# A change to a kernel

A Trainium2 kernel in raw Bass. Each change is traced through the code before it is run; then its result is given, and at the end why.

## The inputs

From the reference program:

~~~python
D_MODEL = 2048
BATCH = 1
SEQ = 256
DEPTH = 2
HEAD_DIM = 128
N_HEADS = D_MODEL // HEAD_DIM
D_MIX = N_HEADS * HEAD_DIM
FOX_HEADS = N_HEADS // 2
NSA_HEADS = N_HEADS - FOX_HEADS
NSA_KV_HEADS = 2
NSA_GROUP = NSA_HEADS // NSA_KV_HEADS
CMP_BLOCK = 32
CMP_STRIDE = 16
SEL_BLOCK = 64
SEL_TOPK = 16
WINDOW = 512
Q_BLOCK = 128
SEL_Q_CHUNK = 16
D_FF = 5632
CONV_WIDTH = 3
ROPE_THETA = 10000.0
FORGET_BIAS_INIT = 3.0
FORCE_BONUS = 1000.0
NEG_INF = -1e30
TINY = 1e-30
EPS = 1e-6
D_IN = 3 * FOX_HEADS * HEAD_DIM + FOX_HEADS + NSA_HEADS * HEAD_DIM + 6 * NSA_KV_HEADS * HEAD_DIM + 3 * NSA_HEADS
kernel_name = "hymba_fox_nsa_convffn_adaln"
_drawn_inputs = setup_inputs
def setup_inputs(seed: int = 0) -> dict:
    key = jax.random.key(seed)
    ks = jax.random.split(key, 20)
    f32 = jnp.float32
    nrm = lambda k, shape, sc: jax.random.normal(k, shape, f32) * sc
    L, D, HD = DEPTH, D_MODEL, HEAD_DIM
    return {
        "x": nrm(ks[0], (BATCH, SEQ, D), 1.0),
        "c": nrm(ks[1], (BATCH, D), 1.0),
        "attn_norm_g": 1.0 + nrm(ks[2], (L, D), 0.01),
        "ffn_norm_g": 1.0 + nrm(ks[3], (L, D), 0.01),
        "w_ada": nrm(ks[4], (L, D, 6 * D), 0.5 * D ** -0.5),
        "b_ada": nrm(ks[5], (L, 6 * D), 0.01),
        "w_in": nrm(ks[6], (L, D, D_IN), D ** -0.5),
        "b_fgate": FORGET_BIAS_INIT + nrm(ks[7], (L, FOX_HEADS), 0.5),
        "cmp_pos_k": nrm(ks[8], (L, CMP_BLOCK, HD), 0.02),
        "cmp_pos_v": nrm(ks[9], (L, CMP_BLOCK, HD), 0.02),
        "w_cmp1_k": nrm(ks[10], (L, CMP_BLOCK * HD, HD), (CMP_BLOCK * HD) ** -0.5),
        "w_cmp2_k": nrm(ks[11], (L, HD, HD), HD ** -0.5),
        "w_cmp1_v": nrm(ks[12], (L, CMP_BLOCK * HD, HD), (CMP_BLOCK * HD) ** -0.5),
        "w_cmp2_v": nrm(ks[13], (L, HD, HD), HD ** -0.5),
        "w_out": nrm(ks[14], (L, D_MIX, D), D_MIX ** -0.5),
        "w_up": nrm(ks[15], (L, D, 2 * D_FF), D ** -0.5),
        "conv_w": nrm(ks[16], (L, CONV_WIDTH, 2 * D_FF), CONV_WIDTH ** -0.5),
        "conv_b": nrm(ks[17], (L, 2 * D_FF), 0.01),
        "w_down": nrm(ks[18], (L, D_FF, D), D_FF ** -0.5),
        "final_norm_g": 1.0 + nrm(ks[19], (D,), 0.01),
    }
def setup_inputs(seed=0):
    import zlib
    import numpy as np
    out = dict(_drawn_inputs(seed))
    spreads = {}
    factors = {'attn_norm_g': 8.0,
     'ffn_norm_g': 8.0,
     'b_ada': 3.967,
     'cmp_pos_k': 8.0,
     'cmp_pos_v': 30.48,
     'conv_b': 8.0,
     'final_norm_g': 34.213}
    for name, (base, spread) in spreads.items():
        noise = np.random.default_rng([zlib.crc32(name.encode()), seed]).standard_normal(out[name].shape)
        drawn = base * np.exp(spread * noise) if base else spread * noise
        out[name] = __import__('jax').numpy.asarray(drawn.astype(out[name].dtype))
    for name, factor in factors.items():
        out[name] = (out[name] * factor).astype(out[name].dtype)
    return out
~~~

## The kernel

This version passes the check below. Parts that the changes do not touch are left out, as marked.

~~~python
from contextlib import ExitStack
import numpy as np
import concourse.bass as bass
from concourse import mybir
ALU = mybir.AluOpType
ACT = mybir.ActivationFunctionType
AX = mybir.AxisListType
F32 = mybir.dt.float32
F32R = mybir.dt.float32r
P = 128
D = 2048
T = 256
TB = T // P
KT = D // P
DEPTH = 2
HD = 128
FOX = 8
NSA = 8
KV = 2
# ... lines 20 to 26 left out
NC = (T - CB) // CS + 1
# ... lines 28 to 33 left out
ZNQ = 3 * FOX
ZKC, ZVC, ZKS, ZVS, ZKW, ZVW = (ZNQ + NSA + KV * n for n in range(6))
ZT = ZNQ + NSA + 6 * KV
SLOTS = 4
ASLOTS = 4
HSLOTS = 2
BANKS = 4
# ... lines 41 to 53 left out
M_SHA, M_SCA, M_GA, M_SHF, M_SCF, M_GF = (KT * n for n in range(6))
# ... lines 55 to 87 left out
    def __init__(self, name, layer, iters, items, groups=0, ktiles=(), first_group=0, after=None, first_chunk=0):
        self.name, self.layer, self.iters, self.items = name, layer, iters, items
        self.groups, self.ktiles, self.first_group = groups, ktiles, first_group
        self.first_chunk = first_chunk
        self.after, self.hands_on = after, False
        if after:
            after.hands_on = True
        self.m_per = sum(x[0] == "M" for x in items)
# ... lines 96 to 99 left out
def weave(groups, steps, adas=()):
# ... lines 101 to 107 left out
def plan():
    four = (4, 4, 4, 4)
    down = (4,) * 8 + (3,) * 4
# ... lines 111 to 114 left out
    def add(name, layer, iters, items, **k):
# ... lines 116 to 120 left out
    for l in range(DEPTH):
        if l == 0:
            add("pre", l, 4, [("P", c, r) for c in range(2) for r in range(KT // 4)])
        nsaa = add("nsaa", l, 3, weave(1, 4, () if l else one), groups=1, ktiles=four)
# ... lines 125 to 129 left out
        nsab = add("nsab", l, 1, items, groups=2, ktiles=four, first_group=3, after=nsaa)
        foxa = add("foxa", l, 1, weave(2, 4, half), groups=2, ktiles=four, after=nsab)
        add("foxb", l, 4, weave(1, 4, heads), groups=1, ktiles=four, first_group=2, after=foxa)
        add("outn", l, 2, weave(2, 2), groups=2, ktiles=(4, 4))
        add("outf", l, 2, weave(2, 2, () if l else (3, 5, 3, 5)), groups=2, ktiles=(4, 4))
        up = add("up", l, 11, weave(2, 4, () if l else (1, 2, 2, 3, 1, 2, 2, 3)), groups=2, ktiles=four)
# ... lines 136 to 142 left out
        x.s0, x.m0, x.a0, x.b0, x.g0, x.r0 = s, m, a, b, g, r
# ... lines 144 to 159 left out
class Chain:
    def __init__(self, eng, sem):
        self.eng, self.sem, self.base, self.k, self.i, self.per = eng, sem, 0, 0, None, 0
    def __call__(self, ins):
# ... lines 164 to 166 left out
        self.eng.wait_ge(self.sem, at)
# ... lines 168 to 178 left out
def trunk(nc, xT, par, pos, consts, w_ada, w_in, w_cmp1_k, w_cmp1_v, w_cmp2_k, w_cmp2_v,
# ... lines 180 to 190 left out
    with ExitStack() as ctx:
# ... lines 192 to 200 left out
        x_sb = place("x_sb", [P, KT, T])
        hb = place("hb", [P, KT, 2 * T], F32R)
        whi = place("whi", [P, HSLOTS, 4, 512], F32R)
        ring = at[0]
        raw = place("raw", [P, SLOTS, 4, 512])
        wlo = place("wlo", [P, SLOTS, 4, 512], F32R, offset=ring)
        par_sb = place("par_sb", [P, V_N])
        mod = place("mod", [P, DEPTH * 6 * KT])
# ... lines 209 to 215 left out
        ub = place("ub", [P, 4, T + 2])
# ... lines 217 to 219 left out
        evb = place("evb", [P, BANKS, T], offset=scratch)
# ... lines 221 to 232 left out
        nrm = place("nrm", [P, KT, T], offset=arena)
# ... lines 234 to 239 left out
        wx = inside("wx", [P, KT, 32])
        wxlo = place("wxlo", [P, KT, 32], F32R, offset=wx_at)
        wxhi = inside("wxhi", [P, KT, 32], F32R)
# ... lines 243 to 275 left out
        ps = ctx.enter_context(nc.psum_tensor("ps", [P, 8, 512], F32))
        sem = {}
        def S(name):
            if name not in sem:
                sem[name] = ctx.enter_context(nc.semaphore(name))
            return sem[name]
        full = [S(f"slot_full{n}") for n in range(SLOTS)]
        ada_full = [S(f"ada_full{n}") for n in range(ASLOTS)]
        acol_ready, sq_added = S("acol_ready"), S("sq_added")
        x_loaded, par_loaded, ext_loaded = S("x_loaded"), S("par_loaded"), S("ext_loaded")
        stored = S("stored")
# ... lines 287 to 293 stand in the diff
        sq_ready, ss_ready, ssb_ready, var_ready, root_ready, t_ready, hh_ready, h_ready = (
            S(n) for n in ("sq_ready", "ss_ready", "ssb_ready", "var_ready", "root_ready", "t_ready",
                           "hh_ready", "h_ready"))
        hhi_ready = S("hhi_ready")
        x_done, cact_ready, ones_ready = S("x_done"), S("cact_ready"), S("ones_ready")
        dve_own, act_own, pool_own = S("dve_own"), S("act_own"), S("pool_own")
        xsq_ready, xhi_ready, xlo_ready, ext_sum, lg_ready, eg_ready, lf_ready, cum_ready, bias_ready = (
            S(n) for n in ("xsq_ready", "xhi_ready", "xlo_ready", "ext_sum", "lg_ready", "eg_ready", "lf_ready",
                           "cum_ready", "bias_ready"))
        xb_ready, gel_ready, cmp_ready, cmpc_ready, vsw_t, vsw_ready = (
            S(n) for n in ("xb_ready", "gel_ready", "cmp_ready", "cmpc_ready",
                           "vsw_t", "vsw_ready"))
        zero_ready, rope_ready, stage_ready, r_ready, s_ready, nb_ready, p_ready, pn_ready = (
            S(n) for n in ("zero_ready", "rope_ready", "stage_ready", "r_ready", "s_ready",
                           "nb_ready", "p_ready", "pn_ready"))
        pt_ready, ptc_ready, pv_ready, ohi_ready, o_done = (
            S(n) for n in ("pt_ready", "ptc_ready", "pv_ready", "ohi_ready", "o_done"))
        def modc(l, tile):
            return mod[:, l * 6 * KT + tile:l * 6 * KT + tile + 1]
        def flat(tile):
            return tile.rearrange("p o t -> p (o t)")
        def rows(w, k0, kn):
            return w[k0 * P:(k0 + kn) * P, :].rearrange("(k p) n -> p k n", p=P)
        def tiles_out(x, i=None):
            n = x.iters if i is None else i
            return n * (4 * x.groups) + (BANKS + 4 * x.g0)
# ... lines 320 to 323 left out
        def _(sp):
            def slot_wait(s, i, x):
                if s < SLOTS:
                    return
                who, counts = {"M": (w_used, nm), "W": (w1_used, nw), "P": (pre_used, na)}[kinds[s - SLOTS]]
# ... lines 329 to 334 left out
            def source(x, i, item):
# ... lines 336 to 340 left out
                if kind == "P":
                    return rows(w_ada, 4 * q, 4)[:, :, bass.ds(i * 1024 + g * 512, 512)]
                k0, kn = sum(x.ktiles[:q]), x.ktiles[q]
                if x.name in ("foxa", "foxb"):
                    return rows(w_in[l], k0, kn)[:, :, bass.ds(i * (512 * x.groups) + (x.first_group + g) * 512, 512)]
                if x.name in ("nsaa", "nsab"):
                    return rows(w_in[l], k0, kn)[:, :, bass.ds(i * 512 + ((x.first_group + g) * 512 + FF0 + FOX), 512)]
                if x.name in ("outn", "outf"):
# ... lines 349 to 353 left out
            def stream(x, i):
                for posn, item in enumerate(y for y in x.items if y[0] != "A"):
                    s = x.s0 + (i if isinstance(i, int) else 1) * x.r_per + posn
                    slot_wait(s, i, x)
                    slot = s % SLOTS
                    src = source(x, i, item)
                    if isinstance(src, list):
                        parts = [(raw[:, slot, :, v * 256:(v + 1) * 256], src[v]) for v in range(2)]
                    else:
                        n_rows = src.shape[1]
                        dst = raw[:, slot].rearrange("p k (j n) -> p (k j) n", n=P) if item[0] == "W" else raw[:, slot]
                        cut = (n_rows + 1) // 2
                        parts = [(dst[:, 0:cut], src[:, 0:cut]), (dst[:, cut:n_rows], src[:, cut:n_rows])]
                    for d_, s_ in parts:
                        sp.dma_start(d_, s_).then_inc(full[slot], 16)
            sp.dma_start(par_sb[:], par).then_inc(par_loaded, 16)
            for x in phases:
                stream(x, 0)
                if x.name == "pre":
                    sp.dma_start(x_sb[:], xT).then_inc(x_loaded, 16)
                if x.name == "nsaa":
# ... lines 375 to 381 left out
                    sp.dma_start(wx[:, :, 0:FOX], rows(w_in[l], 0, KT)[:, :, FF0:FF0 + FOX]).then_inc(ext_loaded, 16)
                    sp.dma_start(wx[:, :, FOX:32], rows(w_in[l], 0, KT)[:, :, NG0:D_IN]).then_inc(ext_loaded, 16)
# ... lines 384 to 391 left out
        def arrived(eng, x, i, posn):
            per, n = x.r_per // SLOTS, ring_pos(x, posn)
            eng.wait_ge(full[n % SLOTS], i * (32 * per) + 32 * (x.s0 // SLOTS + n // SLOTS + 1))
        def k_end(x, q):
            return sum(x.ktiles[:q + 1])
        def early_steps(x):
            if x.name not in ("nsaa", "outn", "outf", "up"):
                return []
            return [n for n, y in enumerate(x.items) if y[0] == "M"][:HSLOTS]
        def following(x):
            name, l = {"foxb": ("outn", x.layer), "outn": ("outf", x.layer), "outf": ("up", x.layer),
                       "down": ("nsaa", x.layer + 1)}.get(x.name, (None, 0))
            return phase(name, l) if name and l < DEPTH else None
        def ada_place(x, c):
            return (6, acc2) if x.name == "pre" and c == 1 else (7, acc)
        def m_pos(x, posn):
            return sum(y[0] == "M" for y in x.items[:posn])
        def m_index(x, i, posn):
# ... lines 410 to 415 stand in the diff
            pe.wait_ge(cact_ready, 1)
            def main_step(x, i, posn):
                _, g, q = x.items[posn]
                m = m_index(x, i, posn)
                slot, high = ring_pos(x, posn) % SLOTS, m_pos(x, posn) % HSLOTS
                pe.wait_ge(lo_ready, m + 1)
                if x.name == "outn":
                    pe.wait_ge(o_done, n_of(x.layer, NSA - 1 + q))
                elif x.name == "outf":
                    pe.wait_ge(o_done, n_of(x.layer, NSA + k_end(x, q)))
                if x.name in ("nsaa", "up"):
                    pe.wait_ge(h_ready, 4 * (2 * x.layer + (x.name == "up")) + q + 1)
                if x.name == "down":
                    pe.wait_ge(act_ready, 1 + FT // 2 * x.layer + (sum(x.ktiles[:q + 1]) + 1) // 2)
                first, last = q == 0, q == len(x.ktiles) - 1
                k0, kn = sum(x.ktiles[:q]), x.ktiles[q]
                rhs = {"down": actb, "outn": ob}.get(x.name, hb)
                for b in range(BANKS):
                    if first:
# ... lines 435 to 443 stand in the diff
                mm.then_inc(w_used, 1)
            def ada_total(x, i, posn, start=True):
                pe.wait_ge(ada_used, a_index(x, i, posn))
                if x.name == "foxa" and m_pos(x, posn) > 3:
                    pe.wait_ge(vsw_ready, x.layer + 1)
                elif x.name == "foxb" and not (isinstance(i, int) and i == 0):
                    pe.wait_ge(o_done, i * 2 + n_of(x.layer, 0))
                bank, sums = ada_place(x, x.items[posn - 1][1])
                for b in range(4):
                    mm = pe.matmul(ps[:, bank, b:b + 1], sums[:, b * P:(b + 1) * P], ones[:, 0:1],
                                   start=start, stop=start)
                if not start:
                    mm = pe.matmul(ps[:, bank, 0:4], ones[:], zeros[:], start=False, stop=True)
                mm.then_inc(ada_sum, 1)
            def ada_half(x, i, posn):
# ... lines 459 to 465 left out
                for b in range(4):
                    if b == 3:
                        pe.wait_ge(ada_used, a_index(x, i, posn + 1))
                    mm = pe.matmul(ps[:, bank, b:b + 1], raw[:, ring_pos(x, posn) % SLOTS, 3, b * P:(b + 1) * P],
                                   cact[:, 4 * r + 3:4 * r + 4], start=False, stop=False)
                mm.then_inc(pre_used, 1)
            def chunk_ends(x, posn):
                for n in range(posn + 1, len(x.items)):
                    if x.items[n][0] == "M":
                        return None
                    if x.items[n][0] == "A" and x.items[n][2] == KT - 1:
                        return n + 1
                return None
            def run(x, after_step=None):
                def body(i):
                    for posn, item in enumerate(x.items):
# ... lines 482 to 488 left out
                        elif item[0] == "P":
                            ada_half(x, i, posn)
                            if item[2] == KT // 4 - 1:
# ... lines 492 to 502 left out
            def norm(n):
                if n:
                    pe.wait_ge(sq_added, BANKS + KT * n)
# ... lines 506 to 510 left out
            def prelude(l, step):
                if step == 0:
                    pe.wait_ge(xlo_ready, l + 1)
                    for k in range(KT):
                        pe.matmul(ps[0:32, 5, :], wxhi[:, k, :], hb[:, k, :], start=k == 0, stop=False)
                        mm = pe.matmul(ps[0:32, 5, T:2 * T], wxlo[:, k, :], hb[:, k, 0:T], start=False, stop=k == KT - 1)
                    mm.then_inc(ext_sum, 1)
                elif step == 2:
                    pe.wait_ge(esum_ready, l + 1)
                    for tb in range(TB):
                        mm = pe.transpose(ps[:, 5, tb * 32:tb * 32 + 32], esum[0:32, tb * P:(tb + 1) * P],
                                          c_sb[0:32, C_ID:C_ID + 32])
                    mm.then_inc(ext_t, 1)
                if step in HIDDEN:
# ... lines 525 to 532 left out
                    for j in range(16):
                        w = raw[:, ring_pos(x, posn) % SLOTS].rearrange("p k (j n) -> p (k j) n", n=P)[:, j, :]
                        mm = pe.matmul(ps[:, 4, 0:KV * NC], w, xb[:, kind, half * 16 + j, :],
                                       start=half == 0 and j == 0, stop=half == 1 and j == 15)
                    mm.then_inc(w1_used, 1)
                if step == 6:
                    pe.wait_ge(lf_ready, l + 1)
                    for tb in range(TB):
                        mm = pe.matmul(ps[0:FOX, 5, P:P + T], lf[:, tb, :],
                                       c_sb[:, C_TRI + tb * T:C_TRI + (tb + 1) * T],
                                       start=tb == 0, stop=tb == TB - 1)
                    mm.then_inc(cum_ready, 1)
                if step == 9:
                    compressed(l, 1)
                if step == 10:
                    pe.wait_ge(bank_free, tiles_out(phase("nsab", l)))
                    pe.wait_ge(cmpc_ready, 2 * l + 2)
                    pe.wait_ge(mod_ready, phase("foxa", l).first_chunk + phase("foxa", l).chunks - 1)
                    for n, tile in enumerate((ZVS, ZVW)):
                        for g in range(KV):
                            for tb in range(TB):
                                dst = ps[:, 6 + n, (g * TB + tb) * P:(g * TB + tb + 1) * P]
                                mm = pe.transpose(dst, z[:, tile + g, tb * P:(tb + 1) * P], ident)
                    mm.then_inc(vsw_t, 1)
            def compressed(l, kind):
                pe.wait_ge(gel_ready, 2 * l + kind + 1)
                if kind == 0:
                    mm = pe.matmul(ps[:, 6, 0:KV * NC], w2[:, 0, :], gel[:], start=True, stop=True)
                else:
                    pe.wait_ge(cmpc_ready, 2 * l + 1)
                    for g in range(KV):
                        mm = pe.matmul(ps[0:NC, 6, g * P:(g + 1) * P], gel[:, g * NC:(g + 1) * NC],
                                       w2[:, 1, :], start=True, stop=True)
                mm.then_inc(cmp_ready, 1)
            def scores(bank, q, keys, n, left=None, right=None):
                for m, (tb, kb) in enumerate(((0, 0), (1, 0), (1, 1))):
                    dst = ps[:, bank, m * P:(m + 1) * P]
                    diag = tb == kb
                    mm = pe.matmul(dst, q[:, tb * P:(tb + 1) * P], keys[:, kb * P:(kb + 1) * P],
                                   start=True, stop=not (left is not None or diag))
                    if left is not None:
                        mm = pe.matmul(dst, left[0:40, tb * P:(tb + 1) * P], right[0:40, kb * P:(kb + 1) * P],
                                       start=False, stop=not diag)
                    if diag:
                        mm = pe.matmul(dst, ident, neg, start=False, stop=True)
# ... lines 578 to 592 left out
            def turn_cs(l, i, j):
# ... lines 594 to 599 left out
                for m in range(2):
                    mm = pe.transpose(ps[:, 4, (m + 2) * P:(m + 3) * P], pr[:, j, 0, m * P:(m + 1) * P], ident)
                mm.then_inc(pt_ready, 1)
            def turn_sw(l, i, j):
                pe.wait_ge(ptc_ready, (i * 2 + j) * 2 + (24 * l + 1))
                pe.transpose(ps[:, 4, 0:P], pr[:, j, 0, 2 * P:3 * P], ident)
                for m in range(3):
                    mm = pe.transpose(ps[:, 4, (m + 1) * P:(m + 2) * P], pr[:, j, 1, m * P:(m + 1) * P], ident)
                mm.then_inc(pt_ready, 1)
            def nsa_values(l, i, j):
# ... lines 610 to 617 left out
                for u in range(2):
                    v, t = vsw[:, u, j], pt[:, u]
                    pe.matmul(ps[:, 7, P:T], v[:, 1, :], t[:, T:3 * P], start=False, stop=False)
                    mm = pe.matmul(ps[:, 7, 0:T], v[:, 0, :], t[:, 0:T], start=False, stop=u == 1)
                mm.then_inc(pv_ready, 1)
# ... lines 623 to 643 left out
            def fox_turn(l, h):
# ... lines 645 to 647 left out
                for m in range(3):
                    mm = pe.transpose(ps[:, 4, (m + 1) * P:(m + 2) * P], pr[:, h % 2, 0, m * P:(m + 1) * P], ident)
                mm.then_inc(pt_ready, 1)
# ... lines 651 to 661 left out
            for l in range(DEPTH):
# ... lines 663 to 666 left out
                run(phase("nsaa", l))
                run(phase("nsab", l), lambda i, step: prelude(l, step))
                run(phase("foxa", l), lambda i, step: prelude(l, 8 + step))
                run(phase("foxb", l), lambda i, step: nsa_heads(l, i, step))
# ... lines 671 to 677 left out
                run(phase("outn", l), lambda i, step: fox_heads(l, 4 * i + step + LEAD))
                run(phase("outf", l), lambda i, step: fox_heads(l, FOX + LEAD) if i == 0 and step == 0 else None)
                norm(2 * l + 1)
                run(phase("up", l))
                run(phase("down", l))
            norm(2 * DEPTH)
        @block.scalar
        def _(act):
            own = Chain(act, act_own)
            act.wait_ge(par_loaded, 16)
            act.activation(cact[:], par_sb[:, V_C:V_C + KT], ACT.Silu).then_inc(cact_ready, 1)
            def split_hi(x, i, posn):
                slot, m = ring_pos(x, posn) % SLOTS, m_pos(x, posn)
                kn = x.ktiles[x.items[posn][2]]
                arrived(act, x, i, posn)
                if not (isinstance(i, int) and i == 0 and x.m0 + m < HSLOTS):
                    act.wait_ge(w_used, i * x.m_per + (x.m0 + m - HSLOTS + 1))
                act.activation(whi[:, m % HSLOTS, 0:kn, :], raw[:, slot, 0:kn, :], ACT.Copy)\
                   .then_inc(hi_ready, 1)
# ... lines 697 to 719 stand in the diff
            def conv_col(l, tile, n):
                return par_sb[:, bass.ds(tile * 3 + (l * V_L + V_CW + n), 1)]
            def out_conv(x, i, g, stage):
                l = x.layer
                G = i * x.groups + g
# ... lines 725 to 733 stand in the diff
                        if b == 0:
                            act.wait_ge(act_ready, G + (n0 + 1))
                        act.wait_ge(bank_free, i * (4 * x.groups) + (BANKS + 4 * (x.g0 + g) + b + 1))
                        act.activation(yb[:, b, :], ub[:, b, 2:T + 2], ACT.Identity,
                                       bias=par_sb[:, bass.ds(tile + (l * V_L + V_CB), 1)],
                                       scale=conv_col(l, tile, 2)).then_inc(conv_y, 1)
                elif stage == 2:
                    act.wait_ge(conv_done, G * 1 + (n0 + 2))
                    act.activation(yb[:, 0:2, :], yb[:, 0:2, :], ACT.Silu).then_inc(silu_done, 1)
                else:
                    act.wait_ge(prod_done, G * 1 + (n0 + 1))
                    act.activation(actb[:, bass.ds(G * 2, 2), 0:T], yb[:, 0:2, :], ACT.Copy).then_inc(acthi, 1)
            def evac(x, i, g, stage):
                (out_conv if x.name == "up" else out_plain)(x, i, g, stage)
            def run(x, beside=None):
                def body(i, first):
                    for posn, item in enumerate(x.items):
                        if item[0] == "M":
                            if not (first and posn in early_steps(x)):
                                split_hi(x, i, posn)
                            _, g, q = item
                            if beside and x.name == "outn":
# ... lines 756 to 758 left out
                            elif q < 4 and not first:
                                evac(x, i - 1, x.groups - 1, q)
                            elif q < 4 and x.after:
                                evac(x.after, x.after.iters - 1, x.after.groups - 1, q)
                            if beside and x.name != "outn":
                                beside(i, m_pos(x, posn))
                if x.m_per:
# ... lines 766 to 769 left out
                    if x.name in ("foxb", "outn"):
                        beside(x.iters, 0)
                    if not x.hands_on:
                        for stage in range(4):
                            evac(x, x.iters - 1, x.groups - 1, stage)
            def norm(n):
                final = n == 2 * DEPTH
                l = n // 2
                if n == 0:
                    act.wait_ge(x_loaded, 16)
                    act.activation(nrm[:], x_sb[:], ACT.Square).then_inc(xsq_ready, 1)
# ... lines 781 to 800 left out
            def prelude(l, step):
                if step == 0:
                    act.wait_ge(ext_loaded, EXT * (l + 1))
                    act.activation(wxhi[:], wx[:], ACT.Copy).then_inc(xhi_ready, 1)
                elif step == 2:
                    act.wait_ge(ext_sum, l + 1)
                    act.activation(esum[0:32, :], ps[0:32, 5, T:2 * T], ACT.Copy).then_inc(ehalf_ready, 1)
# ... lines 808 to 824 left out
            def stage(l, i, j):
# ... lines 826 to 836 left out
            def copy_cs(l, i, j):
                act.wait_ge(pt_ready, i * 4 + (24 * l + 2 * j + 1))
                act.activation(ptc[:], ps[:, 4, 0:TB * P], ACT.Copy)
                act.activation(pt[:, 0, 0:T], ps[:, 4, T:2 * T], ACT.Copy).then_inc(ptc_ready, 1)
# ... lines 841 to 879 left out
            def fox_copy(l, h):
                act.wait_ge(pt_ready, 24 * l + 2 * NSA + h + 1)
                act.activation(vf1[:, h % 2, :], ps[:, 4, 0:P], ACT.Copy)
                act.activation(pt[:, h % 2, :], ps[:, 4, P:4 * P], ACT.Copy).then_inc(ptc_ready, 1)
            def fox_high(l, h):
                act.wait_ge(pv_ready, n_of(l, NSA + h + 1))
                act.activation(hb[:, h, 0:T], ps[:, 7, 0:T], ACT.Copy).then_inc(ohi_ready, 1)
# ... lines 887 to 890 left out
            for l in range(DEPTH):
# ... lines 892 to 904 left out
                run(phase("outf", l))
                split_hi(phase("up", l), 0, 1)
                norm(2 * l + 1)
                run(phase("up", l))
                run(phase("down", l))
                if l + 1 < DEPTH:
                    split_hi(phase("nsaa", l + 1), 0, 1)
            norm(2 * DEPTH)
        @block.vector
        def _(dve):
            own = Chain(dve, dve_own)
            dve.sem_inc(bank_free, BANKS)
            dve.sem_inc(conv_done, 1)
            dve.sem_inc(sq_added, BANKS)
# ... lines 919 to 922 left out
            def split_lo(x, i, posn):
                kn = x.ktiles[x.items[posn][2]]
                slot, high = ring_pos(x, posn) % SLOTS, m_pos(x, posn) % HSLOTS
                dve.wait_ge(hi_ready, m_index(x, i, posn) + 1)
                dve.tensor_tensor(wlo[:, slot, 0:kn, :], raw[:, slot, 0:kn, :],
                                  whi[:, high, 0:kn, :].bitcast(F32), ALU.subtract).then_inc(lo_ready, 1)
# ... lines 929 to 931 left out
            def ada_step(x, i, posn):
                kind, _, kt = x.items[posn]
                if kind == "A":
                    n = sum(y[0] == "A" for y in x.items[:posn])
                    slot, per = n % ASLOTS, x.b_per // ASLOTS
                    dve.wait_ge(ada_full[slot], i * (16 * per) + 16 * (x.b0 // ASLOTS + n // ASLOTS + 1))
                    tiles = [(kt, ada_raw[:, slot, :])]
# ... lines 939 to 942 left out
                for n, (k, tile) in enumerate(tiles):
                    c = cact[:, k:k + 1]
                    if k == 0:
                        a = dve.tensor_scalar(sums[:], tile, c, None, ALU.mult)
                    else:
                        dve.wait_ge(ada_used, a_index(x, i, posn) + n)
                        a = dve.scalar_tensor_tensor(out=sums[:], in0=tile, scalar=c, in1=sums[:],
                                                     op0=ALU.mult, op1=ALU.add)
                    a.then_inc(ada_used, 1)
            def ada_out(x, i, c):
                first = x.first_chunk + c
                dve.wait_ge(ada_sum, i * x.chunks + (first + 1))
                col = i * (4 * x.chunks) + first * 4
                bank, _ = ada_place(x, c)
                dve.tensor_tensor(mod[:, bass.ds(col, 4)], ps[:, bank, 0:4],
                                  par_sb[:, bass.ds(col + V_BA, 4)], ALU.add).then_inc(mod_ready, 1)
# ... lines 959 to 979 stand in the diff
                        dve.wait_ge(sq_ready, n)
                        dve.wait_ge(sq_added, n + (BANKS - 1))
                        dve.tensor_tensor(ssum[:], ssum[:], evb[:, b, :], ALU.add).then_inc(sq_added, 1)
            def conv_col(l, tile, n):
                return par_sb[:, bass.ds(tile * 3 + (l * V_L + V_CW + n), 1)]
            def out_conv(x, i, g, stage):
# ... lines 986 to 998 stand in the diff
                            if tap == 1:
                                dve.wait_ge(conv_y, G * 4 + (4 * n0 + b + 1))
                            a = dve.scalar_tensor_tensor(out=yb[:, b, :], in0=ub[:, b, tap:T + tap],
                                                         scalar=conv_col(l, tile, tap), in1=yb[:, b, :],
                                                         op0=ALU.mult, op1=ALU.add)
                            if tap == 1:
                                if b == BANKS - 1:
                                    own(a)
                            elif b == BANKS - 1:
                                a.then_inc(conv_done, 1)
                elif stage == 2:
                    dve.wait_ge(silu_done, G * 1 + (n0 + 1))
                    dve.tensor_tensor(yb[:, 0:2, :], yb[:, 0:2, :], yb[:, 2:4, :], ALU.mult).then_inc(prod_done, 1)
                else:
                    dve.wait_ge(acthi, G * 1 + (n0 + 1))
                    hi = actb[:, bass.ds(G * 2, 2), 0:T]
                    dve.tensor_tensor(actb[:, bass.ds(G * 2, 2), T:2 * T], yb[:, 0:2, :], hi.bitcast(F32), ALU.subtract)\
                       .then_inc(act_ready, 1)
            def evac(x, i, g, stage):
                (out_conv if x.name == "up" else out_plain)(x, i, g, stage)
            def run(x, beside=None, waits=0):
                ends_late = x.m_per and x.chunks and x.items[-1][0] == "A"
                def body(i, first):
                    pending = None if first or not ends_late else (x, i - 1, x.chunks - 1)
                    if first and late:
                        pending = late.pop()
                    step = None
                    for posn, item in enumerate(x.items):
                        if item[0] == "M":
# ... lines 1028 to 1030 left out
                            if not (first and posn in early_steps(x)):
                                split_lo(x, i, posn)
                            _, g, q = item
                            if beside and x.name == "outn":
# ... lines 1035 to 1037 left out
                            elif q < 4 and not first:
                                evac(x, i - 1, x.groups - 1, q)
                            elif q < 4 and x.after:
                                evac(x.after, x.after.iters - 1, x.after.groups - 1, q)
                            if first and g == 0 and q == len(x.ktiles) - 1 and x.name in ("outf", "down"):
                                own(dve.memset(ssum[:], 0.0))
# ... lines 1044 to 1046 left out
                            if beside and x.name != "outn":
                                beside(i, step, False)
                        elif item[0] == "A":
                            ada_step(x, i, posn)
                            if item[2] == KT - 1:
                                pending = (x, i, item[1])
                        elif item[0] == "P":
# ... lines 1054 to 1056 left out
                            elif item[1:] == (0, 0) and not first:
                                ada_out(x, i - 1, 1)
                    if beside and x.m_per:
                        beside(i, step, True)
                    assert pending is None or ends_late or not x.m_per
                if not x.m_per:
                    for n, (start, end) in enumerate(zip((0,) + PRE_CUTS, PRE_CUTS + (x.iters,))):
                        repeat(dve, start, end, lambda i: body(i, start == 0))
                        if end == x.iters:
                            ada_out(x, x.iters - 1, 1)
# ... lines 1067 to 1074 stand in the diff
                if following(x):
                    split_lo(following(x), 0, 0)
                if x.name in ("foxb", "outn"):
                    beside(x.iters, 0, False)
                if not x.hands_on:
                    for stage in range(4):
                        evac(x, x.iters - 1, x.groups - 1, stage)
                    flush()
            late = []
            def flush():
                if late:
                    ada_out(*late.pop())
            def norm(n):
                final = n == 2 * DEPTH
                if n == 0:
                    def part(step):
                        if step == 0:
                            dve.wait_ge(xsq_ready, 1)
                            dve.tensor_reduce(ssum[:], nrm[:].rearrange("p k t -> p t k"), AX.X, ALU.add)\
# ... lines 1094 to 1104 left out
                    early(phase("nsaa", 0))
# ... lines 1106 to 1108 left out
                else:
                    column_scale(n)
                    root(n)
                    for q in range(4):
                        normed(n, q)
                        if not final and q == 1:
                            split_lo(phase("up", n // 2) if n % 2 else phase("nsaa", n // 2), 0, 1)
# ... lines 1116 to 1119 left out
            def root(n):
                dve.wait_ge(ssb_ready, n + 1)
                dve.tensor_scalar(var[:], ps[:, 5, 0:T], 1.0 / D, EPS, ALU.mult, ALU.add).then_inc(var_ready, 1)
                dve.wait_ge(root_ready, n + 1)
                own(dve.reciprocal(rstd[:], rstd[:]))
            def normed(n, q):
                dve.tensor_tensor(nrm[:, 4 * q:4 * q + 4, :], x_sb[:, 4 * q:4 * q + 4, :],
                                  rstd[:].unsqueeze(1).broadcast_to([P, 4, T]), ALU.mult).then_inc(t_ready, 1)
            def column_scale(n):
# ... lines 1129 to 1133 left out
                dve.scalar_tensor_tensor(out=acol[:], in0=mod[:, l * 6 * KT + scl:l * 6 * KT + scl + KT], scalar=1.0,
                                         in1=par_sb[:, l * V_L + gain:l * V_L + gain + KT],
                                         op0=ALU.add, op1=ALU.mult).then_inc(acol_ready, 1)
# ... lines 1137 to 1141 left out
            def rope(t0, n):
                zz = z[:, t0:t0 + n, :]
                half = HD // 2
                for a, b in ((0, half), (half, 0)):
                    sin = c_sb[b:b + half, C_SIN:C_SIN + T].unsqueeze(1).broadcast_to([half, n, T])
                    last = dve.tensor_tensor(rtmp[a:a + half, 0:n, :], z[b:b + half, t0:t0 + n, :], sin, ALU.mult)
# ... lines 1148 to 1161 left out
            def prelude(l, step, after):
                if after:
                    return
                if step == 0:
                    dve.wait_ge(xhi_ready, l + 1)
                    dve.tensor_tensor(wxlo[:], wx[:], wxhi[:].bitcast(F32), ALU.subtract).then_inc(xlo_ready, 1)
                    dve.wait_ge(bank_free, tiles_out(phase("nsaa", l)))
# ... lines 1169 to 1172 left out
                elif step == 2:
                    dve.wait_ge(ehalf_ready, l + 1)
                    dve.tensor_tensor(esum[0:32, :], ps[0:32, 5, 0:T], esum[0:32, :], ALU.add).then_inc(esum_ready, 1)
                elif step == 4:
# ... lines 1177 to 1180 left out
                    dve.tensor_scalar(lg[:, :, FOX:32], e[:, :, FOX:32], 1.0, None, ALU.mult).then_inc(lg_ready, 1)
# ... lines 1182 to 1190 left out
                elif step == 8:
# ... lines 1192 to 1196 left out
                    dve.tensor_scalar(Lb[32:32 + FOX, :], cum, 1.0, None, ALU.mult).then_inc(bias_ready, 1)
# ... lines 1198 to 1200 left out
                elif step == 10:
                    dve.wait_ge(bank_free, tiles_out(phase("nsab", l)))
# ... lines 1203 to 1212 left out
            def nsa_top(l, i, j):
# ... lines 1214 to 1223 left out
                dve.tensor_scalar(nb[:, 1:3, :], mx[:, 1:3, :], -SCALE, None, ALU.mult).then_inc(nb_ready, 1)
# ... lines 1225 to 1260 left out
            def fox_top(l, h):
# ... lines 1262 to 1265 left out
                dve.tensor_scalar(nb[:, 1, :], mx[:, 1, :], -SCALE, None, ALU.mult).then_inc(nb_ready, 1)
# ... lines 1267 to 1282 left out
            for l in range(DEPTH):
# ... lines 1284 to 1300 left out
                dve.wait_ge(bank_free, tiles_out(phase("outf", l)))
# ... lines 1302 to 1306 left out
                dve.wait_ge(bank_free, tiles_out(phase("down", l)))
# ... lines 1308 to 1310 left out
        def _(pool):
            own = Chain(pool, pool_own)
# ... lines 1313 to 1378 left out
~~~

## The check

Each version is built for the chip and then run in the instruction-level simulator with its race detector on. The run must end, and the outputs must be finite and agree with the reference within bounds. A version can fail by a data race, a semaphore race, a deadlock, NaN or inf, wrong values, a read of memory that it has not written, or a refusal by the build. The simulator fills memory that was never written with NaN and refuses most reads of bytes that still belong to an earlier tile.

## Change 1, to the kernel above

~~~diff
--- before.py
+++ after.py
@@ -287,7 +287,7 @@
         w_used, w1_used, ada_used, pre_used = S("w_used"), S("w1_used"), S("ada_used"), S("pre_used")
         hi_ready, lo_ready = S("hi_ready"), S("lo_ready")
         ada_sum, mod_ready = S("ada_sum"), S("mod_ready")
-        bank_full, half_out, bank_free = S("bank_full"), S("half_out"), S("bank_free")
+        bank_full, bank_free = S("bank_full"), S("bank_free")
         conv_y, conv_done, silu_done, prod_done, acthi, act_ready = (
             S(n) for n in ("conv_y", "conv_done", "silu_done", "prod_done", "acthi", "act_ready"))
         ehalf_ready, esum_ready, ext_t = S("ehalf_ready"), S("esum_ready"), S("ext_t")
@@ -410,6 +410,11 @@
             return i * x.m_per + (x.m0 + sum(y[0] == "M" for y in x.items[:posn]))
         def a_index(x, i, posn):
             return i * x.a_per + (x.a0 + tiles_of_ada(x.items[:posn]))
+        def full_bank(eng, x, i, g, b):
+            if b < BANKS - 1:
+                eng.wait_ge(bank_full, i * (3 * x.groups) + (3 * (x.g0 + g) + b + 1))
+            else:
+                eng.wait_ge(w_used, i * x.m_per + (x.m0 + (g + 1) * (x.m_per // x.groups)))
         @block.tensor
         def _(pe):
             pe.wait_ge(ones_ready, 1)
@@ -435,9 +440,10 @@
                         pe.wait_ge(bank_free, i * (4 * x.groups) + (4 * (x.g0 + g) + b + 1))
                     for k in range(kn):
                         w = slice(b * P, (b + 1) * P)
-                        pe.matmul(ps[:, b, :], whi[:, high, k, w], rhs[:, k0 + k, :],
+                        pe.matmul(ps[:, b, 0:T], whi[:, high, k, w], rhs[:, k0 + k, 0:T],
                                   start=first and k == 0, stop=False)
-                        mm = pe.matmul(ps[:, b, T:2 * T], wlo[:, slot, k, w], rhs[:, k0 + k, 0:T],
+                        pe.matmul(ps[:, b, 0:T], whi[:, high, k, w], rhs[:, k0 + k, T:2 * T], start=False, stop=False)
+                        mm = pe.matmul(ps[:, b, 0:T], wlo[:, slot, k, w], rhs[:, k0 + k, 0:T],
                                        start=False, stop=last and k == kn - 1)
                     if last and b < BANKS - 1:
                         mm.then_inc(bank_full, 1)
@@ -697,23 +703,17 @@
             def early(x):
                 for posn in early_steps(x):
                     split_hi(x, 0, posn)
-            def full_bank(x, i, g, b):
-                if b < BANKS - 1:
-                    act.wait_ge(bank_full, i * (3 * x.groups) + (3 * (x.g0 + g) + b + 1))
-                else:
-                    act.wait_ge(w_used, i * x.m_per + (x.m0 + (g + 1) * (x.m_per // x.groups)))
             def out_plain(x, i, g, stage):
-                squares = x.name in ("outf", "down")
-                if stage == 0:
+                if stage == 0 and x.name in ("nsaa", "nsab", "foxa", "foxb"):
+                    first = 4 * (x.first_group + g) + (ZNQ if x.name in ("nsaa", "nsab") else 0)
                     for b in range(BANKS):
-                        full_bank(x, i, g, b)
-                        act.wait_ge(bank_free, i * (4 * x.groups) + (4 * (x.g0 + g) + b + 1))
-                        if squares:
-                            act.wait_ge(sq_added, i * (BANKS * x.groups) + (x.r0 + BANKS * g + b + 1))
-                        act.activation(evb[:, b, :], ps[:, b, T:2 * T], ACT.Copy).then_inc(half_out, 1)
-                elif stage == 1 and squares:
+                        full_bank(act, x, i, g, b)
+                        act.activation(flat(z[:, bass.ds(i * (4 * x.groups) + (first + b), 1), :]), ps[:, b, 0:T],
+                                       ACT.Copy).then_inc(bank_free, 1)
+                elif stage == 1 and x.name in ("outf", "down"):
                     for b in range(BANKS):
                         act.wait_ge(bank_free, i * (4 * x.groups) + (4 * (x.g0 + g) + b + 1 + BANKS))
+                        act.wait_ge(sq_added, i * (BANKS * x.groups) + (x.r0 + BANKS * g + b + 1))
                         tile = i * (BANKS * x.groups) + (BANKS * g + b)
                         act.activation(evb[:, b, :], flat(x_sb[:, bass.ds(tile, 1), :]), ACT.Square)\
                            .then_inc(sq_ready, 1)
@@ -725,9 +725,9 @@
                 n0 = (x.layer) * (FT // 2)
                 if stage == 0:
                     for b in range(BANKS):
-                        full_bank(x, i, g, b)
+                        full_bank(act, x, i, g, b)
                         act.wait_ge(conv_done, G * 1 + (n0 + 1))
-                        act.activation(ub[:, b, 2:T + 2], ps[:, b, T:2 * T], ACT.Copy).then_inc(half_out, 1)
+                        act.activation(ub[:, b, 2:T + 2], ps[:, b, 0:T], ACT.Copy).then_inc(bank_free, 1)
                 elif stage == 1:
                     for b in range(BANKS):
                         tile = G * 2 + (b % 2 + (b // 2) * FT)
@@ -959,21 +959,14 @@
                 dve.wait_ge(mod_ready, i * x.chunks + (first + 1))
             def out_plain(x, i, g, stage):
                 l = x.layer
-                if stage == 0:
+                if stage == 0 and x.name in ("outn", "outf", "down"):
                     for b in range(BANKS):
-                        n = i * (4 * x.groups) + (4 * (x.g0 + g) + b + 1)
-                        dve.wait_ge(half_out, n)
-                        tile = i * (4 * x.groups) + (4 * (x.first_group + g) + b)
-                        if x.name in ("nsaa", "nsab", "foxa", "foxb"):
-                            at_ = tile + (ZNQ if x.name in ("nsaa", "nsab") else 0)
-                            dve.tensor_tensor(flat(z[:, bass.ds(at_, 1), :]), ps[:, b, 0:T], evb[:, b, :], ALU.add)\
-                               .then_inc(bank_free, 1)
-                        else:
-                            own(dve.tensor_tensor(evb[:, b, :], ps[:, b, 0:T], evb[:, b, :], ALU.add))
-                            gate_ = mod[:, bass.ds(tile + (6 * KT * l + (M_GF if x.name == "down" else M_GA)), 1)]
-                            xt = flat(x_sb[:, bass.ds(tile, 1), :])
-                            dve.scalar_tensor_tensor(out=xt, in0=evb[:, b, :], scalar=gate_, in1=xt,
-                                                     op0=ALU.mult, op1=ALU.add).then_inc(bank_free, 1)
+                        full_bank(dve, x, i, g, b)
+                        tile = i * (4 * x.groups) + (4 * g + b)
+                        gate_ = mod[:, bass.ds(tile + (6 * KT * l + (M_GF if x.name == "down" else M_GA)), 1)]
+                        xt = flat(x_sb[:, bass.ds(tile, 1), :])
+                        dve.scalar_tensor_tensor(out=xt, in0=ps[:, b, 0:T], scalar=gate_, in1=xt,
+                                                 op0=ALU.mult, op1=ALU.add).then_inc(bank_free, 1)
                 elif stage == 1 and x.name in ("outf", "down"):
                     for b in range(BANKS):
                         n = i * (BANKS * x.groups) + (x.r0 + BANKS * g + b + 1)
@@ -986,13 +979,7 @@
                 l = x.layer
                 G = i * x.groups + g
                 n0 = l * (FT // 2)
-                if stage == 0:
-                    for b in range(BANKS):
-                        n = i * (4 * x.groups) + (4 * (x.g0 + g) + b + 1)
-                        dve.wait_ge(half_out, n)
-                        u = ub[:, b, 2:T + 2]
-                        dve.tensor_tensor(u, ps[:, b, 0:T], u, ALU.add).then_inc(bank_free, 1)
-                elif stage == 1:
+                if stage == 1:
                     for tap in (1, 0):
                         for b in range(BANKS):
                             tile = G * 2 + (b % 2 + (b // 2) * FT)
@@ -1067,8 +1054,7 @@
                         beside(n)
                     return
                 body(0, True)
-                per = waits + (BANKS * x.groups if x.name in ("outn", "outf", "down") else 0)
-                per += x.groups * (x.name == "up")
+                per = waits + x.groups * (x.name == "up")
                 own.loop(1, x.iters, per, lambda i: body(i, False))
                 if ends_late:
                     late.append((x, x.iters - 1, x.chunks - 1))
~~~

### Trace

1. Hunks in order.
- Semaphores: `half_out` is dropped.
- `full_bank(eng, ...)` moves to the shared scope and takes an engine.
- PE `main_step`: three matmuls of 256 columns into `ps[:, b, 0:T]` replace one of 512 columns and one into `T:2T`.
- ACT `out_plain`: stage 0 now copies the bank into `z` and increments `bank_free`; the `sq_added` wait moves to stage 1.
- ACT `out_conv`: stage 0 copies `0:T` into `ub` and increments `bank_free`.
- DVE `out_plain`: stage 0 only for outn, outf, down; it reads the bank directly into `x_sb`.
- DVE `out_conv`: stage 0 is gone.
- DVE `run`: `per` loses `BANKS * x.groups`.

2. Is the sum unchanged? Before, columns 0:T held whi·hi, columns T:2T held whi·lo + wlo·hi, and the two halves were added. Now all three go to 0:T. At q=0, k=0 the first matmul has `start=first and k == 0`; the other two have `start=False` over the same columns, so they accumulate. The old `rhs[:, k0 + k, :]` filled 512 columns, so `T:2T` exists in `hb`, `ob` and `actb`. The clear covers bank b only, and each group has its own bank. `mm` is still the last matmul, so `bank_full` and `w_used` fire on completion of the third product. The values agree.

3. Is bank 3 seen full? `w_used` for outn, i=0, g=0: `x.m0 + 1 * (m_per // groups)` = m0+2, reached by the second step of group 0. For i=1, g=1 it is m_per + m0 + 4, with m_per=4. For up, middle trip i=5, g=1: 5·8 + m0 + 8. `bank_full` counts three a group. Only PE increments either, so DVE as a new waiter adds no second source.

4. `bank_free` now has two incrementing engines: ACT for nsaa to foxb and up, DVE for outn, outf and down, plus the initial 4. Can an increment of one meet a wait meant for the other? Take foxb to outn, with G = outn's g0. At q=0 PE waits for 4G+1, 4G+2, 4G+3, 4G+4, which are the ACT copies of foxb's last group. `full_bank` for outn bank 0 needs an increment made at q=1 (`last`), issued after all four waits of q=0. So DVE's first increment, to 4G+5, follows every ACT increment. The same holds for outf to up (q=0 waits on DVE, `last` is q=3), up to down (12 steps) and down to the next layer's nsaa. The initial 4 are required in full by the first group's bank 3. No mixture arises.

5. Self-waits. ACT stage 1 of up waits `bank_free` at `BANKS + 4*(g0+g) + b + 1`, its own increment from stage 0 for that tile. That completes the `ub` write before `yb` reads it. DVE tap 1 waits `conv_y` `G*4 + 4*n0 + b + 1`, which follows that read, so `ub` is visible to DVE without the old stage 0. For the next group ACT waits `conv_done` G+n0+1: 1 at G=0 (initial increment), 6 at G=5, 22 at G=21 in layer 0, before overwriting `ub`. That is set by the final tap-0 instruction. Closed.

6. Same-engine read-after-write on `x_sb`. The removed `own(...)` also made DVE wait for its earlier instructions. The Trainium skill's VectorE page warns that the pipeline drain does not make such a read safe. Is the new `in1=xt` still ordered after the write of the same tile in outn? That write increments `bank_free`; PE waits on it before the next group reuses the bank, and outf's matmuls precede the `full_bank` that DVE waits for. Even the last outn group is waited for by outf's group 0. The chain holds. `gate_` comes from `mod`, and the retained `dve.wait_ge(mod_ready, ...)` after `ada_out` closes that read.

7. Squares. ACT waits `bank_free` at +BANKS (DVE's update of the tile), then `sq_added` `r0 + 4g + b + 1`. With the initial 4 that means the addition of the previous group's bank b is done, so `evb[b]` is free. At g=0 the values r0+1..r0+4 were already reached. DVE stage 1 then waits `sq_ready` and `sq_added` n+3. No cycle: each group's stage 0 precedes its stage 1 on both engines.

8. `own` count. Per trip of up one `own(a)` for each group remains, so 2 = `x.groups`. For outn, outf and down the body has none from evacuation; the `ssum` memset is under `first`, outside the loop. `waits` carries the head work as before. The chain constant agrees.

9. `z` now has ACT as writer. Index: `i*(4*groups) + 4*(first_group+g) + ZNQ + b`, equal to the old `tile + ZNQ`. nsab: first_group 3 gives 12+24 = 36 onward. Readers: DVE prelude step 0 waits `tiles_out(phase("nsaa", l))`, step 10 waits nsab's, and PE step 10 too. Other readers' waits are partly left out; those on PE and ACT needed `bank_free` or a later DVE signal when DVE wrote. DVE readers of fox tiles are not printed. A write onto the old `nrm` contents waits for the group's matmuls, which follow PE's `h_ready` waits for all four quarters.

10. Deadlock at nsab's first step? ACT does `split_hi`, then stage 0 of nsaa's last group, then prelude 0. PE needs `lo_ready` from DVE's `split_lo`, which precedes DVE's `bank_free` wait. ACT's copy needs only PE's finished nsaa work. No cycle. In outn DVE does `split_lo` for q=0 before its stage 0, as far as printed.

11. Operands. DVE `scalar_tensor_tensor` has one PSUM tensor, one SBUF tensor and an SBUF `[P,1]` scalar; the PSUM page allows one PSUM tensor input. ACT reads fp32 PSUM. Banks: the reader follows `full_bank`, the rewriter follows `bank_free`, so PE, ACT and DVE never share a bank at once, which the PSUM collision rule demands. `x.first_group` dropped in the out phases is 0 there by default.

12. Weighing. Nothing certain was found. The riskiest new access is ACT's write of `z`, closed for the printed readers by `bank_free` waits; next is the shared `bank_free`, closed by PE's four waits at q=0. The residue is an unseen DVE reader of `z` that leaned on a wait for DVE's own work instead of `bank_free`, which could now be a data race. The forecast is a pass.

Verdict before the run: it passes the check (chance of passing: 85 in 100).

### Result

The version deadlocked.

~~~text
DeadlockException: Deadlock detected!
simulate(): machine quiescent with 7 timeline(s) still parked — deadlock:
  Core 0: ACT waits for DVE, DVE waits for ACT.
  The program has branches, so an instruction said to be still to come may never run.
  Core 0: ACT is stuck at I-10032 (Activation, kernel.py:742): conv_done (Sem125) is 1 and must be >= 2. DVE I-13358 (TensorScalarPtr, kernel.py:988) would add 1, but comes 11 instructions after I-13340, where DVE is stuck; 7 more instructions would add to it.
  Core 0: DVE is stuck at I-13340 (TensorTensor, kernel.py:1002): acthi (Sem128) is 0 and must be >= 1. ACT I-10037 (Activation, kernel.py:745) would add 1, but comes 3 instructions after I-10032, where ACT is stuck; 7 more instructions would add to it.
  Core 0: PL is stuck at I-16463 (DMACopy, kernel.py:1305): ada_used (Sem116) is 296 and must be >= 297. DVE I-13343 (TensorScalarPtr, kernel.py:949) would add 1, but comes 2 instructions after I-13340, where DVE is stuck; 167 more instructions would add to it.
  Core 0: SP is stuck at I-17375 (FusedRegOps, just before kernel.py:368): w_used (Sem114) is 65 and must be >= 66. PE I-4504 (Matmult, kernel.py:446) adds 1 on each pass of its loop, and PE is stuck in that loop at I-4728; 83 more instructions would add to it.
  Core 0: PE is stuck at I-4728 (EventSemaphore, just before kernel.py:443): lo_ready (Sem119) is 65 and must be >= 66. DVE I-13345 (TensorTensor, kernel.py:927) would add 1, but comes 3 instructions after I-13340, where DVE is stuck; 122 more instructions would add to it.
~~~

## Trying a fix

DVE waits for `acthi` >= 1 at the subtract of `out_conv`, while ACT waits for `conv_done` >= 2 before `Silu`. Both belong to group G = 0 of layer 0, where n0 = 0. The change removed DVE's `if stage == 0` arm and made `stage == 1` the first test, but left the last arm as a bare `else:`. Stage 0 therefore runs the code of stage 3. DVE waits there for `acthi`, which ACT raises only in its own stage 3, after stage 2. Stage 2 needs the `conv_done` increment of DVE's stage 1, which lies behind the stuck wait. PE, SP and Pool starve behind DVE. The repair must make stage 0 do nothing on DVE. Naming stage 3 does so. ACT's `out_conv` keeps its stage 0, and neither `out_plain` has an `else`.

~~~diff
--- before.py
+++ after.py
@@ -997,5 +997,5 @@
                     dve.wait_ge(silu_done, G * 1 + (n0 + 1))
                     dve.tensor_tensor(yb[:, 0:2, :], yb[:, 0:2, :], yb[:, 2:4, :], ALU.mult).then_inc(prod_done, 1)
-                else:
+                elif stage == 3:
                     dve.wait_ge(acthi, G * 1 + (n0 + 1))
                     hi = actb[:, bass.ds(G * 2, 2), 0:T]
~~~

Stage 0 now emits nothing on DVE, so stage 1 runs, `conv_done` reaches 2, ACT's stages 2 and 3 follow, and `acthi` reaches 1 before DVE's stage 3. `act_ready` again gets one increment a group, and the `own` count stays at one a group. The patch adds no access. What remains is a fault in later phases that the deadlock hid, such as an ordering once given by `half_out`; the printed waits show none. Chance of passing: 88 in 100.

The patched version passed the check.

The run confirms that naming stage 3 removes the deadlock and that no second fault showed behind it; the patched version was not run on a chip. The patch cures the fault. It adds no wait and gives up no overlap and no part of the change. The printed code shows no other place to mend: ACT's `out_conv` also ends in a bare `else:`, but still has its own branch for stage 0.

## Why change 1 failed

A bare `else:` takes every value that no earlier branch names. The rule is Python's, and `evac` still passes stage 0. Before the change the `if stage == 0:` branch protected these lines: with stages 0, 1 and 2 all named, the `else:` could only mean stage 3.

A chip would hang too: the waits are circular, and the Trainium skill's PSUM page gives ScalarE and VectorE strict FIFO queues (not run).

The trace in hindsight. Step 1 recorded "DVE `out_conv`: stage 0 is gone", and step 5 built on it, speaking of "the old stage 0" as though calls with that stage now did nothing. Neither looked at what the rest of the chain does with stage 0. Substituting stage=0 into the printed chain would have shown it.

Step 5 did compute `conv_done` as 1 at G=0, for ACT's stage 0. Carrying the same values on to ACT's stage 2, against DVE's order of calls, would have shown the cycle.

Step 10 asked about deadlock but tried only nsab's first step and outn, both through `out_plain`, whose chain has explicit stage tests in the hunk. The up phase, the only one using `out_conv`, was not run through its four stages. Step 12's "Nothing certain was found" fell with that. The counts in steps 3 and 8 recount correctly, and the pass of the patched version agrees with them.

To carry over. When a change removes a branch of an if/elif chain that ends in a bare `else`, substitute the removed value into what remains: unless another branch takes it, callers that still pass it now run the `else` body, with its waits and increments.
